# A change to a kernel

A Trainium2 kernel in raw Bass. Each change is traced through the code before it is run; then its result is given, and at the end why.

## The inputs

From the reference program:

~~~python
D_MODEL = 1024
BATCH = 1
SEQ = 512
DEPTH = 2
HEAD_DIM = 64
ROPE_THETA = 10000.0
RMS_EPS = 1e-6
Q_BLOCK = 128
NEG_INF = -1e30
FORCE = 1e30
POOL_WINDOWS = (2, 4, 8, 16)
POOL_GROUPS = len(POOL_WINDOWS)
POOL_GROUP_DIM = D_MODEL // 16
POOL_DIM = POOL_GROUPS * POOL_GROUP_DIM
POOL_MAXW = max(POOL_WINDOWS)
NSA_HEADS = D_MODEL // 128
NSA_KV_GROUPS = 2
NSA_HPG = NSA_HEADS // NSA_KV_GROUPS
NSA_DIM = NSA_HEADS * HEAD_DIM
NSA_KV_DIM = NSA_KV_GROUPS * HEAD_DIM
CMP_BLOCK = 32
CMP_STRIDE = 16
CMP_HIDDEN = 256
SEL_BLOCK = 64
SEL_COUNT = 16
WINDOW = 512
MOBA_HEADS = 4
MOBA_DIM = MOBA_HEADS * HEAD_DIM
MOBA_BLOCK = 256
MOBA_TOPK = 3
D_FF = ((8 * D_MODEL + 3 * 256 - 1) // (3 * 256)) * 256
IN_SIZES = (POOL_DIM, NSA_DIM, 6 * NSA_KV_DIM, 3 * NSA_HEADS, 3 * MOBA_DIM, 3 * D_MODEL)
IN_COLS = sum(IN_SIZES)
kernel_name = "hybrid_pool_nsa_moba_block"
_drawn_inputs = setup_inputs
def setup_inputs(seed: int = 0) -> dict:
    key = jax.random.key(seed)
    ks = jax.random.split(key, 20)
    f32 = jnp.float32
    def nrm(k, shape, s):
        return jax.random.normal(k, shape, f32) * s
    return {
        "x": nrm(ks[0], (BATCH, SEQ, D_MODEL), 1.0),
        "attn_norm": 1.0 + nrm(ks[1], (DEPTH, D_MODEL), 0.05),
        "w_in": nrm(ks[2], (DEPTH, D_MODEL, IN_COLS), D_MODEL ** -0.5),
        "b_in": nrm(ks[3], (DEPTH, IN_COLS), 0.02),
        "pool_w": nrm(ks[4], (DEPTH, POOL_GROUPS, POOL_GROUP_DIM, POOL_GROUP_DIM), POOL_GROUP_DIM ** -0.5),
        "pool_scale": 1.0 + nrm(ks[5], (DEPTH, POOL_DIM), 0.05),
        "cmp_pos": nrm(ks[6], (DEPTH, 2, CMP_BLOCK, HEAD_DIM), 0.1),
        "cmp_w1": nrm(ks[7], (DEPTH, 2, CMP_BLOCK * HEAD_DIM, CMP_HIDDEN), (CMP_BLOCK * HEAD_DIM) ** -0.5),
        "cmp_b1": nrm(ks[8], (DEPTH, 2, CMP_HIDDEN), 0.02),
        "cmp_w2": nrm(ks[9], (DEPTH, 2, CMP_HIDDEN, HEAD_DIM), CMP_HIDDEN ** -0.5),
        "cmp_b2": nrm(ks[10], (DEPTH, 2, HEAD_DIM), 0.02),
        "w_br_pool": nrm(ks[11], (DEPTH, POOL_DIM, D_MODEL), POOL_DIM ** -0.5),
        "w_br_nsa": nrm(ks[12], (DEPTH, NSA_DIM, D_MODEL), NSA_DIM ** -0.5),
        "w_br_moba": nrm(ks[13], (DEPTH, MOBA_DIM, D_MODEL), MOBA_DIM ** -0.5),
        "w_out": nrm(ks[14], (DEPTH, D_MODEL, D_MODEL), D_MODEL ** -0.5),
        "ffn_norm": 1.0 + nrm(ks[15], (DEPTH, D_MODEL), 0.05),
        "w_gate": nrm(ks[16], (DEPTH, D_MODEL, D_FF), D_MODEL ** -0.5),
        "w_up": nrm(ks[17], (DEPTH, D_MODEL, D_FF), D_MODEL ** -0.5),
        "w_down": nrm(ks[18], (DEPTH, D_FF, D_MODEL), D_FF ** -0.5),
        "final_norm": 1.0 + nrm(ks[19], (D_MODEL,), 0.05),
    }
def setup_inputs(seed=0):
    import zlib
    import numpy as np
    out = dict(_drawn_inputs(seed))
    spreads = {}
    factors = {'cmp_pos': 2.688, 'cmp_b1': 8.0, 'cmp_b2': 7.329}
    for name, (base, spread) in spreads.items():
        noise = np.random.default_rng([zlib.crc32(name.encode()), seed]).standard_normal(out[name].shape)
        drawn = base * np.exp(spread * noise) if base else spread * noise
        out[name] = __import__('jax').numpy.asarray(drawn.astype(out[name].dtype))
    for name, factor in factors.items():
        out[name] = (out[name] * factor).astype(out[name].dtype)
    return out
~~~

## The kernel

This version passes the check below. Parts that the changes do not touch are left out, as marked.

~~~python
from contextlib import ExitStack
import concourse.bass as bass
from concourse import mybir
ALU = mybir.AluOpType
ACT = mybir.ActivationFunctionType
AX = mybir.AxisListType
F32 = mybir.dt.float32
F32R = mybir.dt.float32r
BF16 = mybir.dt.bfloat16
ds = bass.ds
P = 128
D = 1024
S = 512
LAYERS = 2
DK = D // P
QT = S // P
HD = 64
# ... lines 18 to 23 left out
NCMP = (S - 32) // CMP_STRIDE + 1
# ... lines 25 to 28 left out
RING = 4
C_F1, C_MIX, C_AT, C_BR, C_OUT, C_GU, C_DN, NCH = 0, 18, 30, 50, 58, 66, 110, 132
# ... lines 31 to 44 left out
K_ID, K_ONE, K_COS, K_SIN, K_CM0, K_CM1, K_INV, K_INVW, NK = 0, 128, 256, 768, 1280, 1408, 1536, 1568, 1570
POOL_SQ = 6
DVE_LINKS, POOL_LINKS = 58, 30
def trunk(nc, xT, weights, vectors, small, hidden_bias, consts, causal, final_norm, out):
    KB = 1024
    base = 16640
    at = {}
    def place(name, shape, dt, offset):
        at[name] = offset
        return nc.alloc_sbuf_tensor_at(name, shape, dt, offset=base + offset)
# ... lines 55 to 74 left out
    qs = place("qs", [P, 6, S], F32, 128 * KB)
    ks = place("ks", [P, 4, S], F32, 140 * KB)
    vs = place("vs", [P, QT, 4, P], F32, 148 * KB)
    o_all = qs
    pcT = place("pcT", [P, 2, S], F32, 112 * KB)
# ... lines 80 to 86 stand in the diff
    cmp_s = place("cmp_s", [P, QT, 8, NC_PAD], F32, 156 * KB)
    cmp_p = place("cmp_p", [P, QT, 8, NC_PAD], F32, 160 * KB)
# ... lines 89 to 93 left out
    vt = place("vt", [P, 2, S], F32, 180 * KB)
    hid = place("hid", [P, 3, 256], F32, 96 * KB)
# ... lines 96 to 104 stand in the diff
    f_s = place("f_s", [P, 2, S], F32, 172 * KB)
    f_u = place("f_u", [P, 2, S], F32, 176 * KB)
    f_a = place("f_a", [P, 2, S], F32, 180 * KB)
    rstd = place("rstd", [P, S], F32, 184 * KB)
# ... lines 109 to 114 stand in the diff
    ng_hi = place("ng_hi", [P, DK * NG], F32R, o); o += 4 * 192
    ng_lo = place("ng_lo", [P, DK * NG], F32R, o); o += 4 * 192
    k16 = place("k16", [P, 2, P], BF16, o); o += 512
    gt = place("gt", [P, QT, GT_W], F32, o); o += 4 * QT * GT_W
# ... lines 119 to 122 left out
    row_sum = place("row_sum", [P, 4, 3, QT], F32, o); o += 192
# ... lines 124 to 128 left out
    ident = kon[:, K_ID:K_ID + P]
    ones = kon[:, K_ONE:K_ONE + P]
    cos = kon[:, K_COS:K_COS + S]
    sin = kon[:, K_SIN:K_SIN + S]
    cm_neg = kon[:, K_CM0:K_CM0 + QT * NC_PAD].rearrange("p (q n) -> p q n", q=QT)
    cm_one = kon[:, K_CM1:K_CM1 + QT * NC_PAD].rearrange("p (q n) -> p q n", q=QT)
    assert o_end <= nc.sbuf_usable_end, o_end - nc.sbuf_usable_end
    with ExitStack() as ctx:
        def sem(name):
            return ctx.enter_context(nc.semaphore(name))
        bank = [ctx.enter_context(nc.psum_tensor(f"bank{b}", [P, S], F32)) for b in range(8)]
        const_in = sem("const_in")
# ... lines 141 to 195 left out
        cpt_done = sem("cpt_done")
# ... lines 197 to 203 stand in the diff
        at_scale = sem("at_scale")
# ... lines 205 to 207 left out
        at_pv = sem("at_pv")
# ... lines 209 to 233 left out
        class Chain:
# ... lines 235 to 244 left out
            def leave(self):
                base, k, n, step, first = self.outer
                assert self.k - k == step - first * step, (self.s, self.k - k)
# ... lines 248 to 250 left out
        def flat_rows(dram, i):
            return dram[ds(i, 1)].rearrange("a p n -> p (a n)")
        def settle(eng):
            eng.sem_inc(passed, 1)
        def flat(ap):
            return ap.rearrange("p a s -> p (a s)")
        block = ctx.enter_context(nc.Block())
        @block.sync
        def _(sp):
            sp.dma_start(x[:, 0:2, :], xT[:, 0:2, :]).then_inc(x_first, 16)
            with sp.Fori(0, LAYERS) as l:
                sp.wait_ge(h_ready, 16 * l + 1)
                sp.dma_start(vec[:], flat_rows(vectors, l)).then_inc(small_in, 16)
                def loads(first, n):
                    with sp.Fori(0, n // RING) as i:
                        for j in range(RING):
                            slot = (first + j) % RING
                            sp.wait_ge(w_used, NCH * l + RING * i + (first + j + 1))
                            sp.dma_start(w_raw[:, slot, :], flat_rows(weights, NCH * l + RING * i + (first + j))
                                         ).then_inc(raw_in[slot], 16)
                def stack_tokens(kv):
                    if kv == 0:
                        sp.wait_ge(roped, 11 * l + 1)
                    else:
                        sp.wait_ge(y_done, NLIN * l + 2)
                        sp.wait_ge(cb_ready, 2 * l + 1)
                    for g in range(2):
                        src = cmp_src[HD * g:HD * g + HD, kv, :]
                        sp.dma_start(cmp_x[0:HD, g, :], src).then_inc(cx_in, 16)
                        sp.dma_start(cmp_x[HD:P, g, 0:S - 1], src[:, 1:S]).then_inc(cx_in, 16)
                def load_one(c, i=None):
# ... lines 282 to 303 stand in the diff
                loads(16, 4)
                stack_tokens(1)
                loads(20, 4)
                loads(24, 8)
# ... lines 308 to 322 stand in the diff
                sp.wait_ge(fin_done, n + 1)
                sp.dma_start(out[:, n, :], x[:, n, :]).then_inc(stored, 16)
            sp.wait_ge(stored, 16 * DK)
        @block.tensor
        def _(pe):
            pe.sem_inc(w_used, RING)
            pe.sem_inc(ms_done, 1)
# ... lines 330 to 336 stand in the diff
                return nc.tensor.matmul(dst, top, lo, start=False, stop=last, skip_group_check=skip)
            def column_tile(slot, dst, hi, lo, k0=0, k1=DK, each=None):
                for k in range(k0, k1):
                    if each is not None:
                        each(k)
                    mm = split_product(dst, w_top[:, slot, k * P:k * P + P], w_rem[:, slot, k * P:k * P + P],
# ... lines 343 to 349 left out
            with pe.Fori(0, LAYERS) as l:
                def turn_v(n):
# ... lines 352 to 354 left out
                    for t in range(QT):
# ... lines 356 to 374 left out
                def hidden_chunk(c, kv, q):
                    pe.wait_ge(w_ready, NCH * l + c + 1)
                    for jj in range(4):
                        top, rem = (w[:, c % RING, jj * 256:jj * 256 + 256] for w in (w_top, w_rem))
                        hi, lo = (b[:, kv, 4 * q + jj, :] for b in (cmp_bhi, cmp_blo))
                        dst = bank[7 - kv][0:2 * NCMP, 0:256]
# ... lines 381 to 392 left out
                for m, kind in enumerate(MIX):
# ... lines 394 to 427 left out
                    if m == K_END + 2:
                        pe.wait_ge(kc_ready, l + 1)
                        pe.wait_ge(roped, 11 * l + 11)
                        for qt in range(QT):
                            for h in range(8):
                                half = HD * (h % 2)
# ... lines 434 to 438 left out
                def gate_steps(i, t):
                    j, k0 = t // 4, 2 * (t % 4)
                    c = C_AT + j
# ... lines 442 to 454 left out
                for g in range(2):
                    for a in range(4):
                        for m in range(2):
                            mm = nc.tensor.matmul(bank[6][32 * a:32 * a + NCMP, g * HD:g * HD + HD],
                                                  hidT[:, 1, (m * 2 + g) * NCMP:(m * 2 + g + 1) * NCMP],
                                                  sw[:, W_2V + m * HD:W_2V + m * HD + HD], start=m == 0, stop=m == 1)
                mm.then_inc(vc_done, 1)
                pe.wait_ge(cp_ready, l + 1)
                for quad in range(2):
                    for qt in range(QT):
                        mm = nc.tensor.transpose(
                            bank[5 - quad][:, qt * P:qt * P + P],
                            cmp_p[:, qt, 4 * quad:4 * quad + 4, :].rearrange("p h n -> p (h n)"), ident)
# ... lines 468 to 471 left out
                for pair in range(4):
                    half = HD * (pair % 2)
# ... lines 474 to 487 stand in the diff
                    pe.wait_ge(at_exp, 80 * l + 16 * i + (t + 1 + 2))
# ... lines 489 to 492 left out
                    mm.then_inc(at_t, 1)
# ... lines 494 to 499 stand in the diff
                            pe.wait_ge(at_o, 6 * l + i + 1)
                        if h == 3 and last:
                            pe.wait_ge(at_o, 6 * l + 6)
                    for kt in range(qt + 1):
                        mm = nc.tensor.matmul(bank[4 + h % 2][:, qt * HD:qt * HD + HD], pT[:, t % 2, kt, :],
                                              st_v[:, h // 2, kt, HD * (h % 2):HD * (h % 2) + HD],
                                              start=kt == 0, stop=kt == qt)
                    mm.then_inc(at_pv, 1)
                def pair_out(i, dst, branches):
                    pe.wait_ge(at_scale, 20 * l + 4 * i + (2 * branches[-1] + 2 + 2))
                    pe.wait_ge(at_o, 6 * l + i + 1)
                    for qt in range(QT):
                        for s in branches:
                            mm = nc.tensor.matmul(dst[:, qt * P:qt * P + P], o_row[:, s, qt, :], ident,
                                                  start=s == branches[0], stop=s == branches[-1])
                    mm.then_inc(ot_done, 1)
# ... lines 516 to 522 stand in the diff
                            pe.wait_ge(co_ready, l + 1)
                        turn_probs(i, t)
                        if t >= 1:
                            tile_out(i, t - 1, first, last)
                        elif not first:
                            tile_out(i - 1, 15)
                        if t == 2 and not first:
                            pair_out(i - 1, bank[5], (0, 1))
                        if t == 10 and last:
                            pair_out(i, bank[5], (0,))
                        if t >= GATE_AHEAD or not first:
                            gate_steps(i, t)
                scores(0, 0)
# ... lines 536 to 541 left out
                for n in range(DK):
# ... lines 543 to 546 left out
                    slot, b = (C_BR + n) % RING, 3 * (n % 2)
                    column_tile(slot, bank[b][:], abc_hi, abc_lo, 0, 2, each)
                    column_tile(slot, bank[b + 1][:], abc_hi, abc_lo, 2, 6, each)
                    column_tile(slot, bank[b + 2][:], abc_hi, abc_lo, 6, 8, each).then_inc(w_used, 1)
                def out_products(n, k0, k1):
                    slot = (C_OUT + n) % RING
                    for k in range(k0, k1):
                        if n == 0:
                            pe.wait_ge(m_ready, 8 * l + k + 1)
                        mm = split_product(bank[6 + n % 2][:], w_top[:, slot, k * P:k * P + P],
                                           w_rem[:, slot, k * P:k * P + P], mg_hi[:, k, :], mg_lo[:, k, :],
# ... lines 558 to 581 left out
                def down(slot, hi, lo, first, last):
                    for n in range(DK):
                        mm = split_product(bank[n][:], w_top[:, slot, n * P:n * P + P],
                                           w_rem[:, slot, n * P:n * P + P], hi, lo, first, last)
                        if last and n < DK - 1:
# ... lines 587 to 594 left out
                with pe.Fori(0, 4) as i:
                    for j in range(4):
                        pe.wait_ge(w_ready, NCH * l + 4 * i + (C_DN + 2 + j + 1))
                        pe.wait_ge(f_ready, FT * l + 4 * i + (2 + j + 1))
                        down((C_DN + 2 + j) % RING, flat(act_hi[:, ds(4 * i + (2 + j), 1), :]),
                             flat(act_lo[:, ds(4 * i + (2 + j), 1), :]), False, False)
# ... lines 601 to 607 left out
        def _(act):
# ... lines 609 to 615 stand in the diff
            act.wait_ge(x_first, 16)
            def root(count, b=7):
                act.wait_ge(ms_done, count)
                nc.scalar.activation(rstd[:], bank[b][:], ACT.Sqrt, bias=epsb[:, 0:1], scale=1.0 / D
                                     ).then_inc(std_done, 1)
            with act.Fori(0, LAYERS) as l:
                act_order = Chain(act, act_chain, l, 16)
                act.wait_ge(small_in, 16 * l + 16)
                def prep(c, i=None):
                    slot = c % RING
                    if i is None:
                        act.wait_ge(raw_in[slot], 16 * (NCH // RING) * l + 16 * (c // RING + 1))
                    else:
                        act.wait_ge(raw_in[slot], 16 * (NCH // RING) * l + 16 * i + 16 * (c // RING + 1))
                    nc.scalar.copy(w_top[:, slot, :], w_raw[:, slot, :]).then_inc(w_split_hi, 1)
                def norm_tile(k, norm):
# ... lines 632 to 636 left out
                    nc.scalar.copy(h_hi[:, k, :], tmp[:, k % 2, :]).then_inc(xg_done, 1)
# ... lines 638 to 642 left out
                prep(0)
                for k in range(DK):
                    if k == 2:
                        act.wait_ge(x_rest, 16)
# ... lines 647 to 654 stand in the diff
                def blocks_hi(kv):
                    act.wait_ge(cb_ready, 2 * l + kv + 1)
# ... lines 657 to 663 stand in the diff
                    act.wait_ge(lin_evac, NLIN * l + c + 1)
# ... lines 665 to 693 left out
                act.wait_ge(lin_evac, NLIN * l + 19)
# ... lines 695 to 700 stand in the diff
                    if m in (K_END + 1, V_END + 1):
# ... lines 702 to 715 left out
                                                 scale=vec[:, V_PS + t:V_PS + t + 1]).then_inc(a_ready, 1)
# ... lines 717 to 722 stand in the diff
                act.wait_ge(co_done, l + 1)
                for pair in range(4):
                    ins = nc.scalar.copy(o_cmp[:, pair, :], bank[2 + pair][:])
# ... lines 726 to 733 left out
                def turn(i, last):
                    for t in range(16):
                        if t % 2:
                            qt = t % 4
                            act.wait_ge(at_t, 80 * l + 16 * i + (t + 1 + 2))
                            act.wait_ge(at_pv, 80 * l + 16 * i + (t + 1))
                            nc.scalar.copy(pT[:, 1, 0:qt + 1, :],
                                           bank[3][:, 0:(qt + 1) * P].rearrange("p (a b) -> p a b", b=P)
                                           ).then_inc(at_ca, 1)
                        if t + 1 < 16:
                            exp_tile(i, t + 1)
# ... lines 745 to 750 stand in the diff
                            act.wait_ge(lin_evac, NLIN * l + RING * i + (19 + MIX_G + j + 1))
                            nc.scalar.activation(flat(gates[:, ds(RING * i + (MIX_G + j), 1), :]),
                                                 tmp[:, (19 + MIX_G + j) % 2, :], ACT.Tanh,
                                                 bias=gb[:, ds(RING * i + (MIX_G + j + 1), 1)], scale=0.5
                                                 ).then_inc(y_done, 1)
                exp_tile(0, 0)
                with act.Fori(0, 4) as i:
                    turn(i, False)
                turn(4, True)
                act.wait_ge(at_o, 6 * l + 7)
                for k in range(DK):
                    src = a_out[:, k, :] if k < 2 else o_all[:, k - 2, :]
                    nc.scalar.copy(abc_hi[:, k, :], src).then_inc(abc_h, 1)
# ... lines 764 to 766 left out
                for n in range(DK):
                    prep(C_BR + n + 2)
# ... lines 769 to 771 left out
                for n in range(DK):
                    prep(C_OUT + n + 2)
# ... lines 774 to 776 left out
                prep(C_GU + 2)
                root(2 * l + 3)
                def ffn_hi(i, s):
                    act.wait_ge(fa_ready, FT * l + 2 * i + (s + 1))
                    nc.scalar.copy(flat(act_hi[:, ds(2 * i + s, 1), :]), f_a[:, s, :]).then_inc(fa_hi, 1)
                with act.Fori(0, FT // 2) as i:
                    for j in range(4):
                        prep(C_GU + j + 3, i)
# ... lines 785 to 790 left out
                with act.Fori(0, 4) as i:
                    for j in range(4):
                        prep(C_DN + 3 + j, i)
                for f in range(19, FT):
                    prep(C_DN + f)
# ... lines 796 to 804 left out
        def _(dve):
# ... lines 806 to 811 left out
            nc.vector.memset(epsb[:], EPS).then_inc(eps_set, 1)
# ... lines 813 to 819 stand in the diff
            def reciprocal_root(count):
                dve.wait_ge(std_done, count)
                nc.vector.reciprocal(rstd[:], rstd[:]).then_inc(rstd_done, 1)
                dve.wait_ge(rstd_done, count)
                settle(dve)
            with dve.Fori(0, LAYERS) as l:
                order = Chain(dve, dve_chain, l, DVE_LINKS)
                dve.wait_ge(small_in, 16 * l + 16)
                def prep(c, i=None):
                    slot = c % RING
                    dve.wait_ge(w_split_hi, NCH * l + (c + 1) if i is None else NCH * l + 4 * i + (c + 1))
                    nc.vector.tensor_tensor(w_rem[:, slot, :], w_raw[:, slot, :], w_top[:, slot, :], ALU.subtract
                                            ).then_inc(w_ready, 1)
                def norm_tile(k, norm):
                    dve.wait_ge(xg_done, 16 * l + 8 * norm + k + 1)
                    nc.vector.tensor_tensor(h_lo[:, k, :], tmp[:, k % 2, :], h_hi[:, k, :], ALU.subtract
# ... lines 836 to 839 left out
                prep(0)
                for k in range(DK):
# ... lines 842 to 849 stand in the diff
                                        ).then_inc(gb_done, 1)
                dve.wait_ge(ng_w, l + 1)
                nc.vector.tensor_tensor(ng_lo[:], sw[:, W_NG:W_NG + DK * NG], ng_hi[:], ALU.subtract
                                        ).then_inc(ng_split, 1)
                reciprocal_root(2 * l + 1)
                def blocks_rest(kv):
                    dve.wait_ge(cb_hi, 2 * l + kv + 1)
                    nc.vector.tensor_tensor(cmp_blo[:, kv], cmp_b[:, kv], cmp_bhi[:, kv], ALU.subtract
                                            ).then_inc(cb_lo, 1)
                def store_v(n):
                    dve.wait_ge(vt_done, 4 * l + n + 1)
                    nc.vector.tensor_copy(vs[:, :, n, :], bank[4 + n % 2][:].rearrange("p (t f) -> p t f", t=QT)
                                          ).then_inc(v_ready, 1)
                def pool_difference(t):
                    dve.wait_ge(pool_sum, 2 * l + t + 1)
                    for half, total in ((0, pool_b), (1, pool_c)):
                        r = slice(HD * half, HD * half + HD)
                        order.link(nc.vector.tensor_tensor(
                            pool_d[r, t, 0:16], total[r, 16:32], kon[r, K_INV + 16 * t:K_INV + 16 * t + 16], ALU.mult))
                        nc.vector.tensor_tensor(pool_d[r, t, 0:16], pool_d[r, t, 0:16], pool_u[r, 16:32],
                                                ALU.subtract)
                        ins = nc.vector.scalar_tensor_tensor(
                            out=pool_d[r, t, 16:S], in0=total[r, 32:16 + S], scalar=kon[r, K_INVW + t:K_INVW + t + 1],
                            in1=pool_u[r, 32:16 + S], op0=ALU.mult, op1=ALU.subtract)
                    ins.then_inc(d_ready, 1)
                for c in range(18):
                    dve.wait_ge(w_used, NCH * l + c + 1 + RING)
# ... lines 877 to 883 stand in the diff
                    if c == 17:
# ... lines 885 to 891 left out
                def gate_tile(n, i=None):
# ... lines 893 to 896 left out
                    else:
                        j = n - MIX_G
                        b = 7 - j % 2
                        dve.wait_ge(w_used, NCH * l + RING * i + (C_AT + j + 1 + RING))
# ... lines 901 to 906 stand in the diff
                    dve.wait_ge(bias_in, 16 * l + 16)
# ... lines 908 to 924 left out
                for m, kind in enumerate(MIX):
                    prep(C_MIX + m + 2)
                    if m == 4:
                        blocks_rest(1)
                    if m == 3:
                        dve.wait_ge(ngt_done, l + 1)
                        nc.vector.tensor_scalar(gt[:, :, 0:NG],
                                                bank[6][:, 0:QT * NG].rearrange("p (q g) -> p q g", q=QT), 0.5, 0.5,
# ... lines 933 to 944 left out
                    if m == K_END + 3:
                        dve.wait_ge(cs_done, l + 1)
                        for odd in range(2):
                            order.link(nc.vector.tensor_tensor(
                                cmp_s[:, :, odd:8:2, :],
                                bank[5 - odd][:].rearrange("p (q h n) -> p q h n", q=QT, h=4),
                                cm_neg.unsqueeze(2).to_broadcast([P, QT, 4, NC_PAD]), ALU.add))
                        order.link(nc.vector.tensor_reduce(st_c[:, 0, :], s3, AX.X, ALU.max))
                        nc.vector.tensor_tensor(s3, s3, st_c[:, 0, :].unsqueeze(2).to_broadcast([P, 32, NC_PAD]),
                                                ALU.subtract).then_inc(cs_arg, 1)
                    if m == V_END:
                        dve.wait_ge(cs_exp, l + 1)
                        for qt in range(QT):
                            mask = cm_one[:, qt:qt + 1, :].to_broadcast([P, 8, NC_PAD])
                            ins = nc.vector.tensor_tensor(cmp_p[:, qt], cmp_p[:, qt], mask, ALU.mult)
# ... lines 960 to 963 left out
                        order.link(nc.vector.tensor_tensor(
                            st_c[:, 3, :].rearrange("p (q h) -> p q h", q=QT),
                            st_c[:, 2, :].rearrange("p (q h) -> p q h", q=QT),
                            gt[:, :, 0:NG].rearrange("p q (h b) -> p q h b", b=3)[:, :, :, 0], ALU.mult))
# ... lines 968 to 973 stand in the diff
                    for a in range(4):
                        r = slice(32 * a, 32 * a + NCMP)
                        ins = nc.vector.tensor_tensor(vcmp[r, g, HD * (a % 2):HD * (a % 2) + HD],
                                                      bank[6][r, g * HD:g * HD + HD], vec[r, V_CB2V:V_CB2V + HD],
                                                      ALU.add)
                ins.then_inc(vc_ready, 1)
                def max_tile(i, t):
                    n = (t % 4 + 1) * P
                    dve.wait_ge(at_s, 80 * l + 16 * i + (t + 1))
                    nc.vector.tensor_reduce(row_max[:, t % 2:t % 2 + 1], bank[t % 2][:, 0:n], AX.X, ALU.max, negate=True
                                            ).then_inc(at_max, 1)
                def scale_head(i, h):
                    dve.wait_ge(at_pv, 80 * l + 16 * i + (4 * h + 4 + 2))
                    total, inverse, scale = (row_sum[:, h, k, :] for k in range(3))
                    order.link(nc.vector.reciprocal(inverse, total))
                    col = 24 if isinstance(i, int) and i == 4 else 6 * i + (3 * (h % 2) + 1 + h // 2)
                    gate = gt[:, :, col:col + 1] if isinstance(col, int) else gt[:, :, ds(col, 1)]
                    order.link(nc.vector.tensor_tensor(scale.unsqueeze(2), inverse.unsqueeze(2), gate, ALU.mult))
                    half = HD * (h % 2)
                    nc.vector.tensor_tensor(
                        o_row[:, h // 2, :, half:half + HD],
                        bank[4 + h % 2][:, 0:QT * HD].rearrange("p (q f) -> p q f", q=QT),
                        scale.unsqueeze(2).to_broadcast([P, QT, HD]), ALU.mult).then_inc(at_scale, 1)
                def turn(i, first, last):
                    for t in range(16):
                        if t + 1 < 16:
                            max_tile(i, t + 1)
                        elif not last:
                            max_tile(i + 1, 0)
                        if t % 2 == 0:
                            qt = t % 4
                            dve.wait_ge(at_t, 80 * l + 16 * i + (t + 1 + 2))
                            dve.wait_ge(at_pv, 80 * l + 16 * i + (t + 1))
                            nc.vector.tensor_copy(pT[:, 0, 0:qt + 1, :],
                                                  bank[2][:, 0:(qt + 1) * P].rearrange("p (a b) -> p a b", b=P)
                                                  ).then_inc(at_cd, 1)
                        if t % 4 == 0:
                            if t > 0:
                                scale_head(i, t // 4 - 1)
                            elif not first:
                                scale_head(i - 1, 3)
                        if t == 3 and not first:
                            dve.wait_ge(ot_done, 6 * l + i)
                            if isinstance(i, int):
                                o, o_c = o_all[:, 3, :], o_cmp[:, 3, :]
                            else:
                                o, o_c = flat(o_all[:, ds(i - 1, 1), :]), flat(o_cmp[:, ds(i - 1, 1), :])
                            nc.vector.tensor_tensor(o, bank[5][:], o_c, ALU.add).then_inc(at_o, 1)
# ... lines 1022 to 1027 stand in the diff
                            gate_tile(MIX_G + t // 4, i)
                max_tile(0, 0)
                turn(0, True, False)
                with dve.Fori(1, 4) as i:
                    order.enter(i, 3, 8, first=1)
                    turn(i, False, False)
                    order.leave()
                turn(4, False, True)
# ... lines 1036 to 1038 left out
                for k in range(DK):
                    src = a_out[:, k, :] if k < 2 else o_all[:, k - 2, :]
                    dve.wait_ge(abc_h, 8 * l + k + 1)
                    nc.vector.tensor_tensor(abc_lo[:, k, :], src, abc_hi[:, k, :], ALU.subtract
                                            ).then_inc(abc_ready, 1)
                def merged_rest(n):
                    dve.wait_ge(br_hi, 8 * l + n + 1)
                    nc.vector.scalar_tensor_tensor(out=mg_lo[:, n, :], in0=br_m[:, n % 2, :], scalar=0.5,
                                                   in1=mg_hi[:, n, :], op0=ALU.mult, op1=ALU.subtract
                                                   ).then_inc(m_ready, 1)
                for n in range(DK):
                    prep(C_BR + n + 2)
# ... lines 1051 to 1061 left out
                for n in range(DK):
                    prep(C_OUT + n + 2)
# ... lines 1064 to 1069 left out
                prep(C_GU + 2)
                reciprocal_root(2 * l + 2)
                def ffn_rest(i, s):
                    dve.wait_ge(fa_hi, FT * l + 2 * i + (s + 1))
                    nc.vector.tensor_tensor(flat(act_lo[:, ds(2 * i + s, 1), :]), f_a[:, s, :],
                                            flat(act_hi[:, ds(2 * i + s, 1), :]), ALU.subtract).then_inc(f_ready, 1)
                with dve.Fori(0, FT // 2) as i:
                    for j in range(4):
# ... lines 1078 to 1080 left out
                        prep(C_GU + j + 3, i)
# ... lines 1082 to 1084 left out
                with dve.Fori(0, 4) as i:
                    for j in range(4):
                        prep(C_DN + 3 + j, i)
                for f in range(19, FT):
                    prep(C_DN + f)
# ... lines 1090 to 1097 left out
            for n in range(DK):
                nc.vector.scalar_tensor_tensor(out=x[:, n, :], in0=x[:, n, :], scalar=fn[:, n:n + 1], in1=rstd[:],
# ... lines 1100 to 1106 stand in the diff
                pool.wait_ge(ms_done, norm + 1)
                settle(pool)
                order.link(nc.gpsimd.memset(ssq[:], 0.0))
                for k in range(POOL_SQ):
# ... lines 1111 to 1114 left out
                    settle(pool)
            with pool.Fori(0, LAYERS) as l:
# ... lines 1117 to 1119 left out
                def blocks(kv):
                    pool.wait_ge(cx_in, 128 * l + 64 * kv + 64)
                    for b in range(2):
                        src = cmp_x[:, :, 16 * b:16 * b + 16 * NCMP].rearrange("p g (n r) -> p r g n", r=16)[:, 0:16:2]
                        pos = vec[:, V_POS + 16 * kv + 8 * b:V_POS + 16 * kv + 8 * b + 8]
                        ins = nc.gpsimd.tensor_tensor(
# ... lines 1126 to 1131 stand in the diff
                    if kind in ("kc", "k", "q"):
                        s = rope_n % 2
                        dst = {"kc": cmp_src, "k": ks, "q": qs}[kind][:, idx, :]
# ... lines 1135 to 1139 left out
                        nc.gpsimd.tensor_tensor(dst, r_m[:, 0, :], r_m[:, 1, :], ALU.add).then_inc(roped, 1)
# ... lines 1141 to 1143 left out
                    elif kind == "u":
# ... lines 1145 to 1149 left out
                        def window(dst, src, shift):
                            return nc.gpsimd.tensor_tensor(dst[:, 16:16 + S], src[:, 16:16 + S],
                                                           src[:, 16 - shift:16 + S - shift], ALU.add)
# ... lines 1153 to 1248 left out
def kernel(**inputs):
# ... lines 1250 to 1254 left out
    consts, causal = constants(np)
# ... lines 1256 to 1268 left out
~~~

## The check

Each version is built for the chip and then run in the instruction-level simulator with its race detector on. The run must end, and the outputs must be finite and agree with the reference within bounds. A version can fail by a data race, a semaphore race, a deadlock, NaN or inf, wrong values, a read of memory that it has not written, or a refusal by the build. The simulator fills memory that was never written with NaN and refuses most reads of bytes that still belong to an earlier tile. The race detector takes semaphore waits and drains, with what follows from them, as order. Queue order serves between TensorE's matmuls and transposes, except in the row-tile case below; on another engine it does not order a compute instruction's write after an earlier compute instruction's read, whatever the distance. It also counts as data races, when nothing orders them, two engines on one PSUM bank and 32-partition quadrant, reads included; two matmuls from different row tiles of one tiling mode into one bank and quadrant; and two Pool instructions in which different Q7 cores both read or both write the same 16 partitions, the cores being counted from each operand's start partition. A wait on an engine's compute instruction covers its earlier compute instructions. Most reads of SBUF or PSUM bytes last written under another tensor's name are refused, padding included.

## Change 1, to the kernel above

~~~diff
--- before.py
+++ after.py
@@ -80,7 +80,6 @@
     o_cmp = place("o_cmp", [P, 4, S], F32, 120 * KB)
     probs = place("probs", [P, 2, S], F32, 156 * KB)
     pT = place("pT", [P, 2, QT, P], F32, 160 * KB)
-    o_row = place("o_row", [P, 2, QT, P], F32, 180 * KB)
     pool_u = place("pool_u", [P, 16 + S], F32, 156 * KB)
     pool_b = place("pool_b", [P, 16 + S], F32, 156 * KB + 2112)
     pool_c = place("pool_c", [P, 16 + S], F32, 156 * KB + 4224)
@@ -96,9 +95,12 @@
     hidT = place("hidT", [P, 2, 2 * 2 * NCMP], F32, 99 * KB)
     cb1 = place("cb1", [P, 2, 256], F32, 102 * KB)
     ng_sig = place("ng_sig", [P, S], F32, 100 * KB)
-    st_q = place("st_q", [P, 2, S], F32, 168 * KB)
-    st_k = place("st_k", [P, 2, S], F32, 172 * KB)
-    st_v = place("st_v", [P, 2, QT, P], F32, 176 * KB)
+    st_q = place("st_q", [P, 2, S], F32R, 168 * KB)
+    st_kh = place("st_kh", [P, 2, S], F32R, 172 * KB)
+    st_k = place("st_k", [P, 2, S], F32, 176 * KB)
+    st_kl = place("st_kl", [P, 2, S], F32R, 176 * KB)
+    st_v = place("st_v", [P, 2, QT, P], F32, 180 * KB)
+    q_hi = place("q_hi", [P, S], F32R, 186 * KB)
     br_t = place("br_t", [P, 6, S], F32, 168 * KB)
     br_m = place("br_m", [P, 2, S], F32, 180 * KB)
     f_g = place("f_g", [P, 2, S], F32, 168 * KB)
@@ -109,6 +111,7 @@
     ssq = place("ssq", [P, S], F32, 186 * KB)
     tmp = place("tmp", [P, 2, S], F32, 188 * KB)
     kon = place("kon", [P, NK], F32, 192 * KB)
+    o_row = place("o_row", [P, 2, QT, P], F32, 192 * KB + 4 * K_COS)
     o = 192 * KB + 4 * 1576
     vec = place("vec", [P, NV], F32, o); o += 4 * 168
     sw = place("sw", [P, NSW], F32, o); o += 4 * NSW
@@ -197,7 +200,14 @@
         cpt_ready = sem("cpt_ready")
         co_done = sem("co_done")
         co_ready = sem("co_ready")
-        staged = [sem(f"staged{s}") for s in range(2)]
+        trig_in = sem("trig_in")
+        q_rounded = sem("q_rounded")
+        q_split = sem("q_split")
+        k_rounded = sem("k_rounded")
+        k_ready = sem("k_ready")
+        staged_q = [sem(f"staged_q{s}") for s in range(2)]
+        staged_k = [sem(f"staged_k{s}") for s in range(2)]
+        staged_v = [sem(f"staged_v{s}") for s in range(2)]
         at_s = sem("at_s")
         at_max = sem("at_max")
         at_exp = sem("at_exp")
@@ -282,22 +292,41 @@
                     at_c = NCH * l + c if i is None else NCH * l + RING * i + c
                     sp.wait_ge(w_used, at_c + 1)
                     sp.dma_start(w_raw[:, c % RING, :], flat_rows(weights, at_c)).then_inc(raw_in[c % RING], 16)
-                def stage(s, q_src, kv_tile, heads):
-                    sp.dma_start(st_q[:, s, :], q_src).then_inc(staged[s], 16)
+                def stage_q(head):
+                    r = slice(HD * head, HD * head + HD)
+                    sp.dma_start(st_q[0:HD, head, :].bitcast(F32), q_hi[r, :].bitcast(F32)).then_inc(staged_q[head], 16)
+                    return r
+                def stage_q_lo(r, head, q_src):
+                    sp.dma_start(st_q[HD:P, head, :].bitcast(F32), q_src[r, :]).then_inc(staged_q[head], 16)
+                def stage_k(s, kv_tile, g):
+                    for half in range(2):
+                        sp.dma_start(st_k[HD * half:HD * half + HD, s, :], ks[HD * g:HD * g + HD, kv_tile, :]
+                                     ).then_inc(staged_k[s], 16)
+                def stage_v(s, kv_tile, heads):
                     for half, g in enumerate(heads):
-                        sp.dma_start(st_k[HD * half:HD * half + HD, s, :],
-                                     ks[HD * g:HD * g + HD, kv_tile, :]).then_inc(staged[s], 16)
                         sp.dma_start(st_v[:, s, :, HD * half:HD * half + HD],
-                                     vs[:, :, kv_tile, HD * g:HD * g + HD]).then_inc(staged[s], 16)
-                def turn(i, q_srcs, kv_tiles, heads):
-                    for j in range(RING):
-                        load_one(C_AT + RING + j, i)
-                        if j % 2:
-                            s = j // 2
-                            sp.wait_ge(at_pv, 80 * l + 16 * i + (8 * s + 8 + 2))
-                            stage(s, q_srcs[s], kv_tiles[s], heads)
+                                     vs[:, :, kv_tile, HD * g:HD * g + HD]).then_inc(staged_v[s], 16)
+                def turn(i, q_src, k_srcs, v_tiles, heads):
+                    load_one(C_AT + RING, i)
+                    sp.wait_ge(at_s, 80 * l + 16 * i + 8)
+                    stage_k(0, *k_srcs[0])
+                    load_one(C_AT + RING + 1, i)
+                    sp.wait_ge(at_pv, 80 * l + 16 * i + (8 + 2))
+                    stage_v(0, v_tiles[0], heads)
+                    sp.wait_ge(at_s, 80 * l + 16 * i + 12)
+                    settle(sp)
+                    sp.wait_ge(q_split, 6 * l + i + 2)
+                    stage_q_lo(stage_q(0), 0, q_src)
+                    load_one(C_AT + RING + 2, i)
+                    sp.wait_ge(at_s, 80 * l + 16 * i + 16)
+                    stage_q_lo(stage_q(1), 1, q_src)
+                    stage_k(1, *k_srcs[1])
+                    load_one(C_AT + RING + 3, i)
+                    sp.wait_ge(at_pv, 80 * l + 16 * i + (16 + 2))
+                    stage_v(1, v_tiles[1], heads)
                 loads(0, 4)
                 sp.dma_start(sw[:], flat_rows(small, l)).then_inc(sw_in, 16)
+                sp.dma_start(kon[:, K_COS:K_CM0], consts[:, K_COS:K_CM0]).then_inc(trig_in, 16)
                 loads(4, 12)
                 sp.dma_start(flat(cb1[:]), flat_rows(hidden_bias, l)).then_inc(bias_in, 16)
                 stack_tokens(0)
@@ -308,15 +337,26 @@
                 sp.wait_ge(roped, 11 * l + 11)
                 sp.wait_ge(v_ready, 4 * l + 4)
                 for s in range(2):
-                    stage(s, qs[:, 0, :], s, (0, 0))
+                    stage_k(s, s, 0)
+                    stage_v(s, s, (0, 0))
                 load_one(32)
+                sp.wait_ge(q_split, 6 * l + 1)
+                for head in range(2):
+                    stage_q_lo(stage_q(head), head, qs[:, 0, :])
                 load_one(33)
                 for g, turns in ((0, (0, 1)), (1, (1, 3))):
                     with sp.Fori(*turns) as i:
-                        q_src = flat(qs[:, ds(i + 1, 1), :])
-                        turn(i, (q_src, q_src), (0, 1), (g, g))
-                turn(3, (qs[:, 4, :], qs[:, 5, :]), (2, 3), (0, 1))
-                for c in range(50, 56):
+                        turn(i, flat(qs[:, ds(i + 1, 1), :]), ((0, g), (1, g)), (0, 1), (g, g))
+                turn(3, qs[:, 4, :], ((2, 0), (2, 1)), (2, 3), (0, 1))
+                for head in range(2):
+                    sp.wait_ge(at_s, 80 * l + 64 + 4 * head + 4)
+                    if head == 0:
+                        settle(sp)
+                        sp.wait_ge(q_split, 6 * l + 6)
+                    stage_q_lo(stage_q(head), head, qs[:, 5, :])
+                    stage_k(head, 3, head)
+                    load_one(C_AT + 5 * RING + head)
+                for c in range(C_AT + 5 * RING + 2, 56):
                     load_one(c)
                 loads(56, 76)
             for n in range(DK):
@@ -330,7 +370,7 @@
             pe.sem_inc(at_pv, 2)
             pe.sem_inc(at_t, 2)
             pe.wait_ge(eps_set, 6)
-            pe.wait_ge(const_in, 48)
+            pe.wait_ge(const_in, 64)
             def split_product(dst, top, rem, hi, lo, first, last, skip=False):
                 nc.tensor.matmul(dst, top, hi, start=first, stop=False, skip_group_check=skip)
                 nc.tensor.matmul(dst, rem, hi, start=False, stop=False, skip_group_check=skip)
@@ -474,14 +514,20 @@
                     mm = nc.tensor.matmul(bank[2 + pair][:], vcmp[half:half + HD, pair // 2, :],
                                           pcT[half:half + HD, pair // 2, :], start=True, stop=True)
                 mm.then_inc(co_done, 1)
-                def scores(i, t):
-                    s, half, qt = t // 8, HD * (t // 4 % 2), t % 4
-                    if t % 8 == 0:
-                        pe.wait_ge(staged[s], 400 * l + 80 * i + 80)
+                def scores(i, t, moba=False):
+                    h, qt = t // 4, t % 4
+                    head, slot = h % 2, h % 2 if moba else h // 2
+                    if qt == 0 and (h < 2 or moba):
+                        pe.wait_ge(staged_q[head], 192 * l + (32 * i + 32 if h < 2 else 192))
+                    if qt == 0 and (h % 2 == 0 or moba):
+                        pe.wait_ge(k_ready, 12 * l + (8 + h + 1 if moba else 2 * i + (h // 2 + 1)))
                     pe.wait_ge(at_exp, 80 * l + 16 * i + (t + 1))
                     n = (qt + 1) * P
-                    nc.tensor.matmul(bank[t % 2][:, 0:n], st_q[half:half + HD, s, qt * P:qt * P + P],
-                                     st_k[half:half + HD, s, 0:n], start=True, stop=False)
+                    cols = slice(qt * P, qt * P + P)
+                    nc.tensor.matmul(bank[t % 2][:, 0:n], st_q[:, head, cols], st_kh[:, slot, 0:n],
+                                     start=True, stop=False)
+                    nc.tensor.matmul(bank[t % 2][:, 0:n], st_q[0:HD, head, cols], st_kl[0:HD, slot, 0:n],
+                                     start=False, stop=False)
                     nc.tensor.matmul(bank[t % 2][:, qt * P:n], k16[:, 0, :], k16[:, 1, :],
                                      start=False, stop=True).then_inc(at_s, 1)
                 def turn_probs(i, t):
@@ -494,6 +540,8 @@
                 def tile_out(i, t, first=False, last=False):
                     h, qt = t // 4, t % 4
                     pe.wait_ge(at_ca if t % 2 else at_cd, 40 * l + 8 * i + (t // 2 + 2))
+                    if t % 8 == 0:
+                        pe.wait_ge(staged_v[t // 8], 160 * l + 32 * i + 32)
                     if qt == 0:
                         pe.wait_ge(at_scale, 20 * l + 4 * i + (h + 1))
                         if h == 1 and not first:
@@ -516,7 +564,7 @@
                 def attention_turn(i, first, last):
                     for t in range(16):
                         if t + 1 < 16:
-                            scores(i, t + 1)
+                            scores(i, t + 1, last)
                         elif not last:
                             scores(i + 1, 0)
                         if t == 0 and first:
@@ -609,7 +657,8 @@
             act.sem_inc(at_exp, 2)
             act.sem_inc(at_ca, 1)
             act.dma_start(probs[:, 0, 0:P], causal).then_inc(const_in, 16)
-            act.dma_start(kon[:], consts).then_inc(const_in, 16)
+            for cols in (slice(0, K_COS), slice(K_CM0, NK)):
+                act.dma_start(kon[:, cols], consts[:, cols]).then_inc(const_in, 16)
             act.dma_start(fn[:], final_norm).then_inc(const_in, 16)
             act.dma_start(x[:, 2:DK, :], xT[:, 2:DK, :]).then_inc(x_rest, 16)
             act.wait_ge(eps_set, 6)
@@ -647,8 +696,8 @@
                     norm_tile(k, 0)
                 prep(1)
                 squares(2 * l)
-                prep(2)
-                prep(3)
+                for c in (2, 3, 4):
+                    prep(c)
                 act.wait_ge(sw_in, 16 * l + 16)
                 nc.scalar.copy(ng_hi[:], sw[:, W_NG:W_NG + DK * NG]).then_inc(ng_w, 1)
                 root(2 * l + 2)
@@ -657,7 +706,7 @@
                     nc.scalar.copy(cmp_bhi[:, kv], cmp_b[:, kv]).then_inc(cb_hi, 1)
                 roped_n = 0
                 for c in range(18):
-                    if 1 <= c < 17:
+                    if 2 <= c < 17:
                         prep(c + 3)
                     kind, idx = F1[c][1], F1[c][2]
                     t_in, bias = tmp[:, c % 2, :], vec[:, V_B1N + c:V_B1N + c + 1]
@@ -695,6 +744,15 @@
                 act.wait_ge(gb_done, l + 1)
                 nc.scalar.activation(ng_sig[0:NG, :], tmp[0:NG, 0, :], ACT.Tanh, bias=gb[0:NG, 0:1], scale=0.5
                                      ).then_inc(y_done, 1)
+                def split_q_hi(pair, first=False):
+                    if not first:
+                        for head in range(2):
+                            act.wait_ge(staged_q[head], 192 * l + 32 * pair)
+                    src = qs[:, pair, :] if isinstance(pair, int) else flat(qs[:, ds(pair, 1), :])
+                    nc.scalar.copy(q_hi[:], src).then_inc(q_rounded, 1)
+                def split_k_hi(s, count):
+                    act.wait_ge(staged_k[s], 192 * l + count)
+                    nc.scalar.copy(st_kh[:, s, :], st_k[:, s, :]).then_inc(k_rounded, 1)
                 gate_n = 0
                 for m, kind in enumerate(MIX):
                     prep(C_MIX + m + 2)
@@ -717,6 +775,8 @@
                     if m == K_END + 4:
                         act.wait_ge(cs_arg, l + 1)
                         nc.scalar.activation(cmp_p[:], cmp_s[:], ACT.Exp).then_inc(cs_exp, 1)
+                        split_q_hi(0, first=True)
+                        split_k_hi(0, 32)
                 for quad in range(2):
                     act.wait_ge(cpt_done, 2 * l + quad + 1)
                     nc.scalar.copy(pcT[:, quad, :], bank[5 - quad][:]).then_inc(cpt_ready, 1)
@@ -745,6 +805,16 @@
                         elif not last:
                             exp_tile(i + 1, 0)
                         j = t // 4
+                        if t == 1:
+                            split_k_hi(1, 32 * i + 32)
+                        if t == 5 and not last:
+                            split_q_hi(i + 1)
+                        if t == 11 and not last:
+                            split_k_hi(0, 32 * i + 64)
+                        if t == 1 and last:
+                            split_q_hi(5)
+                        if t in (5, 9) and last:
+                            split_k_hi(t // 9, 192)
                         if t % 4 == 1:
                             prep(C_AT + j + 2, i)
                         if t % 4 == 3:
@@ -813,7 +883,7 @@
             nc.vector.memset(kcmp[:], 0.0).then_inc(eps_set, 1)
             nc.vector.memset(vcmp[:], 0.0).then_inc(eps_set, 1)
             nc.vector.memset(gt[:], 1.0).then_inc(eps_set, 1)
-            dve.wait_ge(const_in, 48)
+            dve.wait_ge(const_in, 64)
             nc.vector.tensor_copy(k16[:, 0, :], ident).then_inc(eps_set, 1)
             nc.vector.tensor_copy(k16[:, 1, :], probs[:, 0, 0:P]).then_inc(eps_set, 1)
             dve.wait_ge(eps_set, 6)
@@ -842,8 +912,8 @@
                     norm_tile(k, 0)
                 prep(1)
                 squares(2 * l)
-                prep(2)
-                prep(3)
+                for c in (2, 3, 4):
+                    prep(c)
                 nc.vector.tensor_scalar(qb[:, 0:6], vec[:, V_B1N + 6:V_B1N + 12], QSCALE, None, ALU.mult
                                         ).then_inc(qb_done, 1)
                 nc.vector.tensor_scalar(gb[:, 0:25], vec[:, V_BNG:V_BNG + 25], 0.5, None, ALU.mult
@@ -877,7 +947,7 @@
                     if c >= 2:
                         dve.wait_ge(y_done, NLIN * l + c - 1)
                     nc.vector.tensor_tensor(tmp[:, c % 2, :], bank[c % 4][:], rstd[:], ALU.mult).then_inc(lin_evac, 1)
-                    if 1 <= c < 17:
+                    if 2 <= c < 17:
                         prep(c + 3)
                     if c >= 15:
                         store_v(c - 15)
@@ -901,6 +971,14 @@
                         dve.wait_ge(y_done, NLIN * l + RING * i + (19 + n - 1))
                     nc.vector.tensor_tensor(tmp[:, (19 + n) % 2, :], bank[b][:], rstd[:], ALU.mult
                                             ).then_inc(lin_evac, 1)
+                def split_q_lo(pair):
+                    dve.wait_ge(q_rounded, 6 * l + pair + 1)
+                    q = qs[:, pair, :] if isinstance(pair, int) else flat(qs[:, ds(pair, 1), :])
+                    nc.vector.tensor_tensor(q.bitcast(F32R), q, q_hi[:], ALU.subtract).then_inc(q_split, 1)
+                def split_k_lo(s, count):
+                    dve.wait_ge(k_rounded, 12 * l + count)
+                    nc.vector.tensor_tensor(st_kl[0:HD, s, :], st_k[0:HD, s, :], st_kh[0:HD, s, :], ALU.subtract
+                                            ).then_inc(k_ready, 1)
                 def gelu(kv):
                     c = C_MIX + (V_END if kv else K_END)
                     dve.wait_ge(w_used, NCH * l + c + 1 + RING)
@@ -968,6 +1046,8 @@
                         nc.vector.tensor_tensor(p3, p3, st_c[:, 3, :].unsqueeze(2).to_broadcast([P, 32, NC_PAD]),
                                                 ALU.mult).then_inc(cp_ready, 1)
                         gelu(1)
+                        split_q_lo(0)
+                        split_k_lo(0, 1)
                 store_hidden(1)
                 dve.wait_ge(vc_done, l + 1)
                 for g in range(2):
@@ -1022,6 +1102,16 @@
                         if t == 11 and last:
                             dve.wait_ge(ot_done, 6 * l + 5)
                             nc.vector.tensor_copy(o_all[:, 4, :], bank[5][:]).then_inc(at_o, 1)
+                        if t == 1:
+                            split_k_lo(1, 2 * i + 2)
+                        if t == 5 and not last:
+                            split_q_lo(i + 1)
+                        if t == 11 and not last:
+                            split_k_lo(0, 2 * i + 3)
+                        if t == 1 and last:
+                            split_q_lo(5)
+                        if t in (5, 9) and last:
+                            split_k_lo(t // 9, 11 + t // 9)
                         if t % 4 == 2:
                             prep(C_AT + t // 4 + 2, i)
                         if t % 4 == 3:
@@ -1100,7 +1190,7 @@
                                                op0=ALU.mult, op1=ALU.mult).then_inc(fin_done, 1)
         @block.gpsimd
         def _(pool):
-            pool.wait_ge(const_in, 48)
+            pool.wait_ge(const_in, 64)
             pool.wait_ge(x_first, 16)
             pool.wait_ge(x_rest, 16)
             def squares(order, norm):
@@ -1126,6 +1216,7 @@
                             cmp_b[:, kv, 8 * b:8 * b + 8, :].rearrange("p j (g n) -> p j g n", g=2), src,
                             pos.unsqueeze(2).unsqueeze(3).to_broadcast([P, 8, 2, NCMP]), ALU.add)
                     ins.then_inc(cb_ready, 1)
+                pool.wait_ge(trig_in, 16 * l + 16)
                 rope_n = 0
                 for c in range(18):
                     kind, idx = F1[c][1], F1[c][2]
~~~

### Trace

1. The hunks, in order.
- `o_row` leaves 180 KB.
- `st_q` becomes F32R (168 KB). New: `st_kh` (172), `st_kl` (176) and `q_hi` (186, over `ssq`); `st_k` moves to 176 and `st_v` to 180 (over `vt`).
- `o_row` moves onto the cos/sin columns of `kon`.
- `staged` is replaced by `trig_in`, `q_rounded`, `q_split`, `k_rounded`, `k_ready`, `staged_q/k/v`.
- SP: new staging functions, new `turn`, per-layer cos/sin reload.
- SP: first staging and the tail for pair 5.
- PE: `const_in` 64; `scores` has two F32R matmuls; `tile_out` waits on `staged_v`; the `moba` flag.
- ACT: `kon` in two DMAs; `prep(4)` earlier; `split_q_hi`, `split_k_hi` and their calls.
- DVE: `const_in` 64; `prep(4)` earlier; `split_q_lo`, `split_k_lo` and their calls.
- Pool: `const_in` 64; wait on `trig_in`.

2. `const_in`: causal, two `kon` pieces and `fn` give 4 × 16 = 64, which matches the three waits.

3. `o_row` holds 2·4·128 = 1024 floats, exactly columns 256 to 1279; `cm_neg` starts at 1280. Can the layer-1 reload overtake reads of `o_row`? `loads(0, 4)` ends on `w_used >= 136`, which after the initial 4 means all 132 chunks of layer 0 are consumed, and those follow `pair_out` on PE. The reload restores the name `kon`, and Pool waits `trig_in >= 16l+16`. The first `o_row` write follows `at_pv`, hence `roped >= 11l+11`. The lines that read `cos` and `sin` are left out.

4. `prep(4)` needs the second load of slot 0, which needs `w_used >= 5`, that is chunk 0 consumed. The norm tiles and `prep(0)` stand before it on both engines. The PE lines for chunk 0 are left out; nothing printed makes chunk 0 wait on `root` or `ng_split`. Both engines still prepare chunks 4 to 19 once each, so `w_split_hi` counts hold.

5. Arithmetic of `scores`. `st_q[:, head]` has q_hi in partitions 0–63 and q_lo in 64–127; `st_kh` has k_hi of one group in both halves. Matmul 1 gives q_hi·k_hi + q_lo·k_hi, matmul 2 adds q_hi·k_lo. Only the first has `start=True`. The 64-row matmul always starts at partition 0, so no second row tile enters the bank. In turn 4, h = 0,1 use `qs[4]` with `(2,0)`, `(2,1)`; h = 2,3 use `qs[5]` with `(3,0)`, `(3,1)`. `scores(4, 0)` arrives with `moba=False` and gives head 0, slot 0, `k_ready` 9, the same as 8+0+1.

6. Counts per layer.
- `staged_k[s]`: 32 first, 32i+64 after SP turn i, 160 after turn 3, 192 after the tail. ACT waits 32 before the loop, 32i+32 (slot 1, t=1), 32i+64 (slot 0, t=11), then 192 twice.
- `k_rounded`: 1, then 2i+2 and 2i+3, then 10, 11, 12. DVE waits the same numbers; PE waits 2i+1, 2i+2, then 10, 11, 12.
- `staged_q[head]`: six pairs × 32 = 192.
- `staged_v[s]`: five stagings × 32 = 160.
- `q_split`: 1, then i+2 (2 to 5), then 6.
All agree with the strides 192, 12, 160 and 6.

7. Can a later DMA fill an earlier wait? The next `stage_k(0)` needs `at_s >= 16i+8`, which follows `k_ready`, which follows ACT's wait. Slot 1 needs 16i+16 likewise. The next `stage_q` needs `q_split >= i+2`, which follows ACT's waits on both `staged_q`, and `at_s` 16i+12 or 16i+16, which follow PE's waits. `stage_v` needs `at_pv` 16i+10 or 16i+18, after `tile_out` t=7 or t=15. Each wait is passed before new increments are issued.

8. Overwrites. Slot 0 of K is read by t=0–7, slot 1 by t=8–15, head 0 of Q by t=0–3 and 8–11, head 1 up to t=15; the `at_s` thresholds 8, 16, 12, 16 cover these. In the tail, 68 and 72 cover h=0 and h=1. ACT's write of `st_kh` follows `staged_k` and therefore those reads. `split_k_lo` reads `st_k` and writes `st_kl` in place after `k_rounded`; PE reads only `st_kl[0:HD]`, the rows written under that name, and the next DMA rewrites all 128 rows as `st_k`. Within a layer, `q_hi` is rewritten only after both `staged_q` waits. `split_q_lo` destroys `qs[pair]` after DVE's `cs_done` wait, so the compressed scores have read it. `o_all[i-1]` is written after `ot_done`, behind PE's `staged_q` waits for that pair. `stage_v` over `vt` follows `v_ready >= 4l+4`.

9. `q_hi` over `ssq`. The first write follows `root(2l+2)` on ACT, which waited `ms_done`. The FFN-norm `memset(ssq)` waits only on `ms_done >= 2l+2` in the printed lines, which does not order it after attention. Its place in the Pool program is left out, so this stays open.

10. Progress, turn 0. SP loads 34 (chunk 30 done, t=3), stages K0 (`at_s` 8), loads 35, stages V0, stages Q0 (`q_split` 2 from DVE t=5), loads 36, stages Q1 and K1, loads 37. ACT needs 34 at t=9, K0 at t=11, 35 at t=13. PE's `scores(1, 0)` at t=15 needs Q0 and `k_ready` 3, both earlier. Turn 2 repeats this with 42 to 45. Turn 4: `q_split` 6 comes at t=1, `at_s` 68 at t=2; `scores(4, 8)` at t=7 needs the splits of t=5, `scores(4, 12)` at t=11 those of t=9; chunk 50 is loaded before ACT's t=9 `prep`. No cycle appears.

11. Before the loop, ACT blocks at `m == K_END + 4` on `staged_k[0]`, which needs `loads(24, 8)` finished, so chunk 27 consumed, and `v_ready` 4. Chunk 27 is prepared at m=7. `K_END`, `V_END` and `MIX` are left out, so whether PE reaches chunk 27 without later ACT or DVE work cannot be settled.

12. Legality. The Trainium skill, "DMA: Bandwidth & Descriptors", states that a float32r destination always casts and that casts belong to GpSimd's queue. The SP DMAs view both sides as F32 through `.bitcast(F32)`, so no cast is asked. `st_q` is thus an F32R matmul operand whose writer is typed F32, unlike the printed engine-written F32R tensors. Its values were rounded by the ACT copy and the DVE subtract. Whether the build accepts such a writer, the Trainium skill does not say. The DVE inputs start in the same quadrant.

13. Weighing. No printed line gives a certain fault: counts, overwrites and names close. Open are a build refusal of `st_q` (met first if real), the early block of step 11, and the `ssq` memset. The riskiest traced access is the DMA into `st_k` over `st_kl`, closed by `sp.wait_ge(at_s, 80 * l + 16 * i + 8)` and its +16 counterpart. The forecast is a pass, held with moderate confidence.

Verdict before the run: it passes the check (chance of passing: 48 in 100).

### Result

The version passed the check.

## Why change 1 passed

A near version read memory that it had not written, or went out of bounds:

~~~text
RuntimeError: Attempt to read data for sbuf tensor q_hi_bytes_97 (id: 54) accessed memory that's potentially conflicting with
  - q_hi_95 (line 54, 
~~~

From that version to this one:

~~~diff
--- before.py
+++ after.py
@@ -102,7 +102,4 @@
     st_v = place("st_v", [P, 2, QT, P], F32, 180 * KB)
     q_hi = place("q_hi", [P, S], F32R, 186 * KB)
-    st_q_bytes = place("st_q_bytes", [P, 2, S], F32, 168 * KB)
-    q_hi_bytes = place("q_hi_bytes", [P, S], F32, 186 * KB)
-    q_lo = place("q_lo", [P, 6, S], F32R, 128 * KB)
     br_t = place("br_t", [P, 6, S], F32, 168 * KB)
     br_m = place("br_m", [P, 2, S], F32, 180 * KB)
@@ -298,8 +295,8 @@
                 def stage_q(head):
                     r = slice(HD * head, HD * head + HD)
-                    sp.dma_start(st_q_bytes[0:HD, head, :], q_hi_bytes[r, :]).then_inc(staged_q[head], 16)
+                    sp.dma_start(st_q[0:HD, head, :].bitcast(F32), q_hi[r, :].bitcast(F32)).then_inc(staged_q[head], 16)
                     return r
                 def stage_q_lo(r, head, q_src):
-                    sp.dma_start(st_q_bytes[HD:P, head, :], q_src[r, :]).then_inc(staged_q[head], 16)
+                    sp.dma_start(st_q[HD:P, head, :].bitcast(F32), q_src[r, :]).then_inc(staged_q[head], 16)
                 def stage_k(s, kv_tile, g):
                     for half in range(2):
@@ -318,4 +315,5 @@
                     stage_v(0, v_tiles[0], heads)
                     sp.wait_ge(at_s, 80 * l + 16 * i + 12)
+                    settle(sp)
                     sp.wait_ge(q_split, 6 * l + i + 2)
                     stage_q_lo(stage_q(0), 0, q_src)
@@ -354,4 +352,5 @@
                     sp.wait_ge(at_s, 80 * l + 64 + 4 * head + 4)
                     if head == 0:
+                        settle(sp)
                         sp.wait_ge(q_split, 6 * l + 6)
                     stage_q_lo(stage_q(head), head, qs[:, 5, :])
@@ -975,9 +974,6 @@
                 def split_q_lo(pair):
                     dve.wait_ge(q_rounded, 6 * l + pair + 1)
-                    at_pair = pair if isinstance(pair, int) else ds(pair, 1)
-                    src, dst = qs[:, at_pair, :], q_lo[:, at_pair, :]
-                    if not isinstance(pair, int):
-                        src, dst = flat(src), flat(dst)
-                    nc.vector.tensor_tensor(dst, src, q_hi[:], ALU.subtract).then_inc(q_split, 1)
+                    q = qs[:, pair, :] if isinstance(pair, int) else flat(qs[:, ds(pair, 1), :])
+                    nc.vector.tensor_tensor(q.bitcast(F32R), q, q_hi[:], ALU.subtract).then_inc(q_split, 1)
                 def split_k_lo(s, count):
                     dve.wait_ge(k_rounded, 12 * l + count)
~~~

The exposed place is the staging of Q, where SP DMAs move bytes that engines wrote into F32R views. The deciding rule comes from the check: most reads of SBUF or PSUM bytes last written under another tensor's name are refused.

The near version placed `q_hi_bytes` over `q_hi` at 186 KB. ACT wrote `nc.scalar.copy(q_hi[:], src)`, and `stage_q` read `q_hi_bytes[r, :]`; the message names that pair, `q_hi_bytes_97` against `q_hi_95`. This version reads `q_hi[r, :].bitcast(F32)`, the writer's own name with another dtype.

Two more mismatches of that kind go with it, neither reached in that run (not run): `st_q_bytes` was written where `scores` reads `st_q`, and `q_lo` was written where `stage_q_lo` reads `qs`. Now the DMAs write `st_q[...].bitcast(F32)` and DVE writes `q.bitcast(F32R)`. The two added `settle(sp)` lines change no tensor name, and the message does not concern them.

The F32 view also keeps SP's copies from casting; the Trainium skill, "DMA: Bandwidth & Descriptors", gives casts to GpSimd's queue and says a float32r destination always casts.

The alias of `st_k` and `st_kl` at 176 KB holds because PE reads only `st_kl[0:HD, slot, 0:n]`, the rows `split_k_lo` wrote, and `stage_k` rewrites all 128 rows before `split_k_hi` reads them. The near version's addresses were the same, so its refusal concerns names; the simulator pass settles nothing about the chip.

The trace in hindsight. Steps 6 to 8 carried the forecast: the strides 192, 12, 160 and 6 recount, as do the `at_s` thresholds 8, 12, 16, 68, 72. Step 8 checked names for `st_k`/`st_kl` but only order for `q_hi`; step 12 read the `.bitcast(F32)` views as a legality matter and never said that they keep reader and writer under one name, which is what the near version broke. Steps 3, 4, 9 and 11 rested on left-out lines. The result settles the open doubts for this check: the build accepts the F32-typed writer of `st_q`, ACT's early wait on `staged_k[0]` does not deadlock, and the `ssq` memset is not reported as a race.

To carry over. When a raw Bass change needs a second dtype over the same SBUF bytes, check for every read that the last writer used the same tensor name; here a `.bitcast` of the writer's tensor passed where a second `place` at that offset was refused. For most reads, an alias holds only where the bytes read were last written under the name that reads them, as with `st_k` and `st_kl`.
